# A change to a kernel

A Trainium2 kernel in Tile. Each change is traced through the code before it is run; then its result is given, and at the end why.

## The inputs

From the reference program:

~~~python
D_MODEL = 1024
BATCH = 1
SEQ = 1024
DEPTH = 1
DEC_BATCH = 1
DEC_SEQ = 32
PAST_LEN = 512
CHUNK = 64
MIX_WIDTH = D_MODEL
GLA_WIDTH = MIX_WIDTH // 2
GLA_HEADS = 4
GLA_DV = GLA_WIDTH // GLA_HEADS
GLA_DK = GLA_DV // 2
GLA_KEY_WIDTH = GLA_HEADS * GLA_DK
GLA_RANK = 16
GLA_GATE_TEMP = 16.0
GMLP_WIDTH = MIX_WIDTH - GLA_WIDTH
GMLP_GROUPS = 4
GMLP_GROUP_DIM = GMLP_WIDTH // GMLP_GROUPS
GMLP_CHUNK = 128
D_FF = 4 * D_MODEL
N_IN = 2 * GLA_KEY_WIDTH + 2 * GLA_WIDTH + GLA_RANK + 2 * GMLP_WIDTH
DN_ALPHA = (2 * DEPTH) ** 0.25
DN_BETA = (8 * DEPTH) ** -0.25
LN_EPS = 1e-5
RMS_EPS = 1e-6
kernel_name = "hybrid_gla_gmlp_streaming_encoder_step"
_first_inputs = setup_inputs
_narrow_inputs = setup_inputs
~~~

The reference program's inputs, by name, type and shape:

~~~text
x_prompt: float32 [1, 1024, 1024]
x_sample: float32 [1, 32, 1024]
state_gla: float32 [1, 1, 4, 64, 128]
c_prompt: float32 [1, 1024]
c_sample: float32 [1, 1024]
ln_in_g: float32 [1024]
ln_in_b: float32 [1024]
w_ada: float32 [1, 1024, 6144]
b_ada: float32 [1, 6144]
w_in: float32 [1, 1024, 2576]
w_gate2: float32 [1, 16, 256]
b_gate2: float32 [1, 256]
gla_norm_g: float32 [1, 128]
gmlp_ln_g: float32 [1, 512]
gmlp_ln_b: float32 [1, 512]
w_spatial: float32 [1, 4, 128, 128]
b_spatial: float32 [1, 4, 128]
w_o: float32 [1, 1024, 1024]
b_o: float32 [1, 1024]
ln1_g: float32 [1, 1024]
ln1_b: float32 [1, 1024]
w_up: float32 [1, 1024, 4096]
b_up: float32 [1, 4096]
w_down: float32 [1, 4096, 1024]
b_down: float32 [1, 1024]
ln2_g: float32 [1, 1024]
ln2_b: float32 [1, 1024]
~~~

## The kernel

This version passes the check below. Parts that the changes do not touch are left out, as marked.

~~~python
import math
from contextlib import ExitStack
import numpy as np
import concourse.bacc as _bacc
import concourse.bass as bass
import concourse.tile as tile
from concourse import mybir
from concourse.bass_utils import run_bass_kernel_spmd as _run
F32 = mybir.dt.float32
F32R = mybir.dt.float32r
U32 = mybir.dt.uint32
AF = mybir.ActivationFunctionType
ALU = mybir.AluOpType
AX = mybir.AxisListType
PSUM = bass.MemoryType.PSUM
DRAM = bass.MemoryType.DRAM
P = 128
D = 1024
T = 1056
KT = 8
ALPHA = 2.0 ** 0.25
LN_EPS = 1e-5
RMS_EPS = 1e-6
GCLAMP = -640.0
RSH = 2.0 ** -16
BLK = [(0, 384), (384, 384), (768, 288)]
WIN = [[(0, 128, 0), (128, 128, 0), (256, 128, 0)],
       [(0, 128, 0), (128, 128, 0), (256, 128, 0)],
       [(0, 128, 0), (128, 128, 0), (256, 32, 1)]]
SEG = [[(0, 384, 0)], [(0, 384, 0)], [(0, 256, 0), (256, 32, 1)]]
PV = {}
_o = 0
for _n, _w in (("c_p", 8), ("c_s", 8), ("b_ada", 48), ("ln_in_g", 8), ("ln_in_b", 8), ("b_o", 8),
               ("ln1_g", 8), ("ln1_b", 8), ("b_down", 8), ("b_up", 32), ("b_gate2", 2), ("gla_norm_g", 1)):
    PV[_n] = (_o, _w)
    _o += _w
NPV = _o
U_Q, U_K, U_R, U_ZU, U_V, U_ZV, U_O, U_UP, U_DN, U_ADA = 0, 2, 4, 8, 12, 16, 20, 28, 60, 92
NU = 92 + 48
class Order:
    def __init__(self):
        self.now = 0.0
        self.streams = []
    def add(self, gen, prio):
        s = [prio, self.now, gen, None]
        self.streams.append(s)
        self.streams.sort(key=lambda x: x[0])
        return s
    def run(self, until):
        while until in self.streams:
            best = None
            for s in self.streams:
                if s[3] is not None and not s[3]():
                    continue
                if s[1] <= self.now:
                    best = s
                    break
                if best is None or s[1] < best[1]:
                    best = s
            assert best is not None, "no stream can go on"
            self.now = max(self.now, best[1])
            best[3] = None
            try:
                r = next(best[2])
            except StopIteration:
                self.streams.remove(best)
                continue
            if callable(r):
                best[3] = r
            elif isinstance(r, float):
                best[1] = max(self.now, r)
            else:
                self.now += r[0]
                best[1] = self.now + r[1]
def cost(n):
    return max(n / 2.4, 106.0) + 2.0
def build(tc, io):
    nc = tc.nc
    V, S, G, PE, DM = nc.vector, nc.scalar, nc.gpsimd, nc.tensor, nc.sync
    order = Order()
    ctx = ExitStack()
    with ctx:
        ctx.enter_context(tc.manual_schedule(engines={mybir.EngineType.PE}))
        cst = ctx.enter_context(tc.tile_pool(name="cst", bufs=1))
        actp = ctx.enter_context(tc.tile_pool(name="actp", bufs=1))
        dram = ctx.enter_context(tc.tile_pool(name="dram", bufs=1, space=DRAM))
        sm = ctx.enter_context(tc.tile_pool(name="sm", bufs=4))
        wp = ctx.enter_context(tc.tile_pool(name="wp", bufs=1))
        cur = {}
        bufs_of = {"t1": 2, "tmp": 2}
        def mm():
            return cur["ps"].tile([P, 512], F32, tag="mm", name="mm", bufs=cur["mm"])
        pv = cst.tile([P, NPV], F32, name="pv")
        DM.dma_start(pv, io["pv"])
        ident = cst.tile([P, P], F32, name="ident")
        DM.dma_start(ident, io["ident"])
        mhalf = cst.tile([P, 1], F32, name="mhalf")
        V.memset(mhalf, -0.5)
        def col(name, k, n=1):
            o = PV[name][0]
            return pv[:, o + k:o + k + n]
        def colb(ap, w):
            return ap.rearrange("p (k o) -> p k o", o=1).to_broadcast([P, w, 2])
        def bc2(name, k=0, w=None):
            w = w or PV[name][1]
            return colb(col(name, k, w), w)
        def split(hl, st):
            S.copy(hl[:, 0], st)
            V.tensor_tensor(hl[:, 1], st, hl[:, 0].bitcast(F32), ALU.subtract)
        class Units:
            def __init__(self, us):
                self.us, self.raw, self.hl, self.i = us, [], [], 0
            def ahead(self, nl, ns):
                while len(self.raw) < min(nl, len(self.us)) or len(self.hl) < min(ns, len(self.us)):
                    if len(self.raw) - len(self.hl) < 2 and len(self.raw) < min(nl, len(self.us)):
                        st = wp.tile([P, 1024], F32, tag="wst", name="wst", bufs=2)
                        DM.dma_start(st, io["w"][self.us[len(self.raw)]])
                        self.raw.append(st)
                    else:
                        hl = wp.tile([P, 2, 1024], F32R, tag="whl", name="whl", bufs=3)
                        split(hl, self.raw[len(self.hl)])
                        self.hl.append(hl)
            def get(self, u, n=1):
                assert self.us[self.i] == u, (self.us[self.i], u)
                r0 = self.i
                self.i += n
                self.ahead(r0 + 5, r0 + 3)
                return self.hl[r0:self.i] if n > 1 else self.hl[r0]
        sc = cst.tile([P, KT, 32], F32, name="sc")
        V.memset(sc, 0.0)
        S.activation(sc[:, :, 0], col("c_p", 0, 8), AF.Silu)
        S.activation(sc[:, :, 1], col("c_s", 0, 8), AF.Silu)
        mod = cst.tile([P, 48, 2], F32, name="mod")
        def ada_half(pt, h, units):
            for k in range(KT):
                g = k % 4
                PE.matmul(pt[32 * g:32 * g + 32, 256 * h:256 * h + 256], sc[:, k],
                          units[k // 4][:, 256 * (k % 4):256 * (k % 4) + 256],
                          start=(k < 4), stop=(k >= 4), tile_position=(0, 32 * g))
        def ada_ev(pt, pool, bufs):
            ev = pool.tile([P, 512], F32, tag="ge", name="adaev", bufs=bufs)
            V.tensor_copy(ev, pt)
            return ev
        def ada_fin(ev, t0s):
            tp = mm()
            for t in range(4):
                PE.transpose(tp[:, 128 * t:128 * t + 128], ev[:, 128 * t:128 * t + 128], ident)
            tv = tp.rearrange("p (t g c) -> p t c g", t=4, g=4)
            for h, t0 in enumerate(t0s):
                dst = mod[:, t0:t0 + 2, :]
                V.tensor_reduce(dst, tv[:, 2 * h:2 * h + 2, 0:2, :], AX.X, ALU.add)
                V.tensor_tensor(dst, dst, bc2("b_ada", t0, 2), ALU.add)
        def modc(c, k=0, w=8):
            return mod[:, 8 * c + k:8 * c + k + w, :]
        def vec(name):
            return cst.tile([P, KT, 2], F32, name=name)
        def row_stats(src, n):
            st = sm.tile([P, 2, 6], F32, tag="bst", name="bst")
            for i, s_ in enumerate(src):
                V.bn_stats(st[:n, i], s_)
            mv = sm.tile([P, 2], F32, tag="mv", name="mv")
            V.bn_aggr(mv[:n], st[:n, :len(src)])
            rs = sm.tile([P, 1], F32, tag="rs", name="rs")
            G.tensor_scalar(rs[:n], mv[:n, 1:2], LN_EPS, None, ALU.add)
            G.tensor_tensor(rs[:n], rs[:n], mhalf[:n], ALU.pow)
            nb = sm.tile([P, 1], F32, tag="nb", name="nb")
            V.tensor_scalar(nb[:n], mv[:n, 0:1], rs[:n], -1.0, ALU.mult, ALU.mult)
            return rs, nb
        def turn(tiles, b, k):
            pt = mm()
            for (off, n, _), t in zip(WIN[b], tiles):
                PE.transpose(pt[:, off:off + n], t[:n, 128 * k:128 * k + 128], ident[:n, :n])
            return pt
        def split_affine(dst, pt, k, b, av, cv, tmp):
            for off, n, c in SEG[b]:
                V.tensor_scalar(tmp[:, off:off + n], pt[:, off:off + n], av[:, k, c:c + 1], cv[:, k, c:c + 1],
                                ALU.mult, ALU.add)
            for off, n, c in SEG[b]:
                S.activation(dst[:, 0, k, off:off + n], pt[:, off:off + n], AF.Identity,
                             scale=av[:, k, c:c + 1], bias=cv[:, k, c:c + 1])
            n = BLK[b][1]
            G.tensor_tensor(dst[:, 1, k, :n], tmp[:, :n], dst[:, 0, k, :n].bitcast(F32), ALU.subtract)
        PASS = ((0, 0), (0, 1), (1, 0))
        def fm_mm(pt, hl, act, n, korder, done):
            ks = list(korder)
            for i, k in enumerate(ks):
                for j, (a, b_) in enumerate(PASS):
                    PE.matmul(pt[:, :n], hl[:, a, 128 * k:128 * k + 128], act[:, b_, k, :n],
                              start=(i == 0 and j == 0), stop=(i == 7 and j == 2))
                if i % 2 == 1:
                    if i == 7:
                        done(pt)
                    yield 6 * cost(n), 0
        def fm_tile(hl, act, n, done, korder=range(KT)):
            yield from fm_mm(mm(), hl, act, n, korder, done)
        def tm_part(pt, hls, act, off, n, width, ks):
            per = 1024 // width
            for k in ks:
                hl, kk = hls[k // per], k % per
                for j, (a, b_) in enumerate(PASS):
                    PE.matmul(pt[:n, :width], act[:, a, k, off:off + n],
                              hl[:, b_, width * kk:width * kk + width],
                              start=(k == 0 and j == 0), stop=(k == 7 and j == 2))
        hT = [actp.tile([P, 2, KT, BLK[b][1]], F32R, tag=f"act{b}", name=f"hT{b}") for b in range(3)]
        mix = [None] * 3
        base = dram.tile([KT, P, T], F32, name="base")
        def proj_act(u0, ms, func, pool, tag):
            for m in ms:
                hl = wu.get(u0 + m)
                for b in range(3):
                    n = BLK[b][1]
                    def done(pt):
                        if func == AF.Gelu:
                            ge = pool.tile([P, 384], F32, tag=tag, name="gu", bufs=bufs_of[tag])
                            S.activation(ge[:, :n], pt[:, :n], func)
                            V.tensor_tensor(mix[b][:, 4 + m], mix[b][:, 4 + m], ge[:, :n], ALU.mult)
                        else:
                            S.activation(mix[b][:, m], pt[:, :n], func)
                    yield from fm_tile(hl, hT[b], n, done)
        a1, c1 = vec("a1"), vec("c1")
        ag, ab = cst.tile([P, KT], F32, name="ag"), cst.tile([P, KT], F32, name="ab")
        main_units = ([U_ZU + m for m in range(4)] + [U_R + m for m in range(4)]
# ... lines 223 to 229 left out
        with tc.tile_pool(name="pa", bufs=1, reuse_waits="tile") as pa, \
                tc.tile_pool(name="psa", bufs=1, space=PSUM, reuse_waits="tile") as psa:
            cur["ps"], cur["mm"] = psa, 8
            xs, at = {}, {}
            sent = [0.0]
            def loaded(key, nbytes):
                sent[0] = max(sent[0], order.now) + nbytes / 290.0
                at[key] = sent[0] + 3000.0
            def load_x(b, wi, t):
                off, n, _ = WIN[b][wi]
                s0 = BLK[b][0] + off
                DM.dma_start(t[:n], io["x"][s0:s0 + n])
                xs[b, wi] = t
                loaded(("x", b, wi), n * 4096)
            def x_tile():
                return pa.tile([P, D], F32, tag="x", name="x", bufs=5)
            def norm_x(b, wi):
                n, t = WIN[b][wi][1], xs[b, wi]
                rs, nb = row_stats([t[:n, 0:512], t[:n, 512:1024]], n)
                S.activation(t[:n], t[:n], AF.Identity, scale=rs[:n], bias=nb[:n])
            f0 = actp.tile([P, 3, 1024], F32, tag="fm0", name="st0")
            f1 = actp.tile([P, 3, 1024], F32, tag="fm1", name="st1")
            f2 = actp.tile([P, 2, 1024], F32, tag="fm2", name="st2")
            stage = [f0[:, i] for i in range(3)] + [f1[:, i] for i in range(3)] + [f2[:, i] for i in range(2)]
            for _ in range(3):
                t = wp.tile([P, 2, 1024], F32, tag="whl", name="wst2", bufs=3)
                stage += [t[:, 0], t[:, 1]]
            ua, zraw, zvw = [], [], []
            def load_ada(kp):
                r = []
                for i, (cb, j) in enumerate(((4 + kp, 0), (4 + kp, 1), (kp, 0), (kp, 1))):
                    if not stage:
                        f = actp.tile([P, 2, 1024], F32, tag="fm0", name="st3")
                        stage.extend([f[:, 0], f[:, 1]])
                    t = stage.pop(0)
                    DM.dma_start(t, io["w"][U_ADA + 2 * cb + j])
                    r.append(t)
                ua.append(r)
                loaded(("ada", kp), 4 * 524288)
            def load_zv(i):
                st = wp.tile([P, 1024], F32, tag="wst", name="wst", bufs=2)
                DM.dma_start(st, io["w"][U_ZV + i])
                zraw.append(st)
                loaded(("zv", i), 524288)
            load_x(0, 0, x_tile())
            load_ada(0)
            load_x(0, 1, x_tile())
            load_x(0, 2, x_tile())
            load_zv(0)
            load_ada(1)
            load_zv(1)
            load_x(1, 0, x_tile())
            load_ada(2)
            load_zv(2)
            load_x(1, 1, x_tile())
            load_ada(3)
            load_zv(3)
            wsT = pa.tile([P, 4, 128], F32, name="wsT")
            DM.dma_start(wsT, io["wsT"])
            tril = pa.tile([P, 128], F32, name="tril")
            DM.dma_start(tril, io["trilT"])
            gl_g = pa.tile([P, 512], F32, name="gl_g")
            gl_b = pa.tile([P, 512], F32, name="gl_b")
            DM.dma_start(gl_g, io["gmlp_g"].to_broadcast([P, 512]))
            DM.dma_start(gl_b, io["gmlp_b"].to_broadcast([P, 512]))
            bsp = pa.tile([P, 4, 128], F32, name="bsp")
            DM.dma_start(bsp, io["b_sp"].to_broadcast([P, 512]).rearrange("p (g i) -> p g i", g=4))
            loaded("consts", 10 * 131072)
            def x_late():
                yield lambda: adak[0] >= 3
                for a_, b_ in (((1, 2), (2, 0)), ((2, 1), (2, 2))):
                    t = wp.tile([P, 2, 1024], F32, tag="whl", name="xw", bufs=3)
                    load_x(*a_, t[:, 0])
                    load_x(*b_, t[:, 1])
            V.tensor_scalar(ag, col("ln_in_g", 0, 8), ALPHA, None, ALU.mult)
            V.tensor_scalar(ab, col("ln_in_b", 0, 8), ALPHA, None, ALU.mult)
            adak, hk, xn = [0], [0, 0, 0], {}
            def ada_first():
                for kp in range(4):
                    yield at["ada", kp]
                    pt = mm()
                    ada_half(pt, 0, ua[kp][0:2])
                    ada_half(pt, 1, ua[kp][2:4])
                    ev = ada_ev(pt, pa, 3)
                    yield 2050, 900
                    ada_fin(ev, (8 + 2 * kp, 2 * kp))
                    k = 2 * kp
                    r = slice(k, k + 2)
                    V.scalar_tensor_tensor(a1[:, r], modc(1, k, 2), 1.0, bc2("ln_in_g", k, 2), ALU.add, ALU.mult)
                    V.scalar_tensor_tensor(c1[:, r], modc(1, k, 2), 1.0, bc2("ln_in_b", k, 2), ALU.add, ALU.mult)
                    V.tensor_tensor(c1[:, r], c1[:, r], modc(0, k, 2), ALU.add)
                    yield 450, 0
                    adak[0] = kp + 1
            def x_rows():
                for b in range(3):
                    for wi in range(3):
                        yield lambda: ("x", b, wi) in at
                        yield at["x", b, wi]
                        norm_x(b, wi)
                        yield 0, 500
                        xn[b, wi] = 1
            def zv_split():
                for i in range(4):
                    yield at["zv", i]
                    hl = pa.tile([P, 2, 1024], F32R, tag="zvw", name="zvw", bufs=4)
                    split(hl, zraw[i])
                    zvw.append(hl)
                yield at["consts"]
                V.tensor_tensor(wsT, wsT, tril.rearrange("p (o i) -> p o i", o=1).to_broadcast([P, 4, 128]), ALU.mult)
            def to_h():
                for b in range(3):
                    yield lambda: all((b, wi) in xn for wi in range(3))
                    n_ = BLK[b][1]
                    if b:
                        yield 0, 2500
                    for k in range(KT):
                        yield lambda: adak[0] > k // 2
                        pt = turn([xs[b, wi] for wi in range(3)], b, k)
                        tmp = pa.tile([P, 384], F32, tag="t1", name="t1", bufs=2)
                        split_affine(hT[b], pt, k, b, a1, c1, tmp)
                        bs = pa.tile([P, 384], F32, tag="bs", name="bs", bufs=2)
                        S.activation(bs[:, :n_], pt[:, :n_], AF.Identity, scale=ag[:, k:k + 1], bias=ab[:, k:k + 1])
                        DM.dma_start(base[k, :, BLK[b][0]:BLK[b][0] + n_], bs[:, :n_])
                        yield 3 * 110, 900
                        hk[b] = k + 1
            mixed = [0]
            def mix_tiles():
                if not mixed[0]:
                    mixed[0] = 1
                    mix[:] = [actp.tile([P, KT, BLK[b][1]], F32, tag=f"fm{b}", name=f"mix{b}") for b in range(3)]
            def zv_rows(pt, b, off, n, c):
                ge = pa.tile([P, 512], F32, tag="ge", name="ge", bufs=3)
                S.activation(ge[:n], pt[:n], AF.Gelu)
                rs, nb = row_stats([ge[:n]], n)
                V.tensor_scalar(ge[:n], ge[:n], rs[:n], nb[:n], ALU.mult, ALU.add)
                G.tensor_tensor(ge[:n], ge[:n], gl_g[:n], ALU.mult)
                V.tensor_tensor(ge[:n], ge[:n], gl_b[:n], ALU.add)
                if c:
                    DM.dma_start(io["v_s"], ge[:n])
                return ge
            def zv_mix(ge, b, off, n):
                mix_tiles()
                sp = mm()
                for g in range(4):
                    PE.matmul(sp[:, 128 * g:128 * g + n], ge[:n, 128 * g:128 * g + 128], wsT[:n, g, :n],
                              start=True, stop=True)
                V.tensor_tensor(mix[b][:, 4:8, off:off + n],
                                sp.rearrange("p (g i) -> p g i", g=4)[:, :, :n], bsp[:, :, :n], ALU.add)
            spat = [0]
            def zv_tail(pt, b, wi):
                off, n, c = WIN[b][wi]
                ge = zv_rows(pt, b, off, n, c)
                yield 0, 7000
                zv_mix(ge, b, off, n)
                yield 900, 0
                spat[0] += 1
            def zv_main():
                zp = [mm() for _ in range(3)]
                for k in range(KT):
                    yield lambda: hk[0] > k and len(zvw) > k // 2
                    if k % 2 == 0:
                        yield 0, 1000
                    for wi in range(3):
                        tm_part(zp[wi], zvw, hT[0], 128 * wi, 128, 512, (k,))
                        if k == 7:
                            order.add(zv_tail(zp[wi], 0, wi), 1)
                        yield 3 * cost(512), 0
                for b in (1, 2):
                    for wi, (off, n, c) in enumerate(WIN[b]):
                        pt = mm()
                        for k in range(0, KT, 2):
                            yield lambda: hk[b] > k + 1
                            tm_part(pt, zvw, hT[b], off, n, 512, (k, k + 1))
                            if k == 6:
                                order.add(zv_tail(pt, b, wi), 1)
                            yield 6 * cost(512), 0
                yield lambda: spat[0] >= 7
                yield from proj_act(U_ZU, (0,), AF.Gelu, pa, "t1")
                yield lambda: spat[0] == 9
            def prefetch():
                yield lambda: hk[2] == 8
                wu.ahead(2, 2)
            m = order.add(zv_main(), 5)
            order.add(x_rows(), -2)
            order.add(ada_first(), -1)
            order.add(x_late(), -1)
            order.add(zv_split(), 0)
            order.add(to_h(), 2)
            order.add(prefetch(), 3)
            order.run(m)
            mix_tiles()
        with tc.tile_pool(name="pb", bufs=1, reuse_waits="tile") as pb, \
                tc.tile_pool(name="psb", bufs=1, space=PSUM, reuse_waits="tile") as psb:
            cur["ps"], cur["mm"] = psb, 4
            wgl = pb.tile([P, KT, 16], F32, name="wgl")
            wg2 = pb.tile([96, 256], F32, name="wg2")
            wgr = pb.tile([P, KT, 32], F32R, name="wgr")
            msk = pb.tile([P, 4, 32], U32, name="msk")
            ones = pb.tile([P, P], F32, name="ones")
            cb_ = pb.tile([P, 3], F32, name="cb")
            glr = pb.tile([96, 384], F32, name="glr")
            att_t = [pb.tile([P, 2, 128], F32, name=f"att{i}") for i in range(2)]
            cmp_t = [pb.tile([P, 2, 32], F32, name=f"cmp{i}") for i in range(2)]
            DM.dma_start(wgl, io["w_glr"])
            DM.dma_start(wg2, io["w_g2"])
            DM.dma_start(msk, io["msk"])
            def consts_b():
                V.tensor_copy(wgr[:, :, 0:16], wgl)
                V.tensor_tensor(wgr[:, :, 16:32], wgl, wgr[:, :, 0:16].bitcast(F32), ALU.subtract)
                G.memset(ones, 1.0)
                G.memset(cb_[:, 0:1], 1.0)
                G.memset(cb_[:, 1:2], RMS_EPS * RSH)
                G.memset(cb_[:, 2:3], 0.5 * math.log(RSH))
                for t in att_t + cmp_t:
                    G.memset(t, 0.0)
            exp_set = []
            def act(*a, **k):
                with tc.issue_after(exp_set[0]):
                    S.activation(*a, **k)
            class Pair:
                def __init__(self, p):
                    self.p = p
                    self.q, self.k, self.v, self.b, self.dd = [], [], [], [], []
                    self.st = [pb.tile([P, 128], F32, name=f"st{p}{c}") for c in range(2)]
                    DM.dma_start(self.st[1], io["state"][128 * p:128 * p + 128])
                    self.elem = 0
                    self.out = 0
                    self.normed = 0
            prs = [Pair(0), Pair(1)]
            def tmp384(name):
                return pb.tile([P, 384], F32, tag="tmp", name=name, bufs=2)
            def proj_glr():
                for b in range(3):
                    n = BLK[b][1]
                    pt = mm()
                    for k in range(KT):
                        for j in range(2):
                            PE.matmul(pt[:32, :n], wgr[:, k], hT[b][:, j, k, :n], start=(k == 0 and j == 0),
                                      stop=(k == 7 and j == 1))
                    V.tensor_copy(glr[32 * b:32 * b + 32, :n], pt[:32, :n])
                    yield 16 * cost(n), 0
            def proj_qk(pr, which):
                lst = getattr(pr, which)
                hl = wu.get((U_Q if which == "q" else U_K) + pr.p)
                for b in range(3):
                    n = BLK[b][1]
                    if pr.p and b > 0:
                        yield lambda: prs[0].elem >= 3 * b
                    def done(pt):
                        t = pb.tile([P, 384], F32, tag=which, name=which, bufs=4)
                        if which == "q":
                            S.mul(t[:, :n], pt[:, :n], 0.125)
                        else:
                            S.copy(t[:, :n], pt[:, :n])
                        lst.append(t)
                    yield from fm_tile(hl, hT[b], n, done)
            def proj_v(pr):
                hls = wu.get(U_V + 2 * pr.p, 2)
                for b in range(3):
                    for wi, (off, n, c) in enumerate(WIN[b]):
                        if pr.p:
                            yield lambda: prs[0].out > 3 * b + wi
                        pt = mm()
                        for ks in ((0, 1, 2, 3), (4, 5, 6, 7)):
                            tm_part(pt, hls, hT[b], off, n, 256, ks)
                            if ks[0]:
                                t = pb.tile([P, 256], F32, tag="v", name="v", bufs=9)
                                S.copy(t[:n], pt[:n, :256])
                                pr.v.append(t)
                            yield 12 * cost(256), 0
            def gate(pr):
                p = pr.p
                for b in range(3):
                    n = BLK[b][1]
                    yield lambda: prs[0].elem + prs[1].elem >= 3 * (3 * p + b - 1)
                    pt = mm()
                    r = slice(32 * b, 32 * b + 32)
                    PE.matmul(pt[:, :n], wg2[r, 128 * p:128 * p + 128], glr[r, :n], start=True, stop=True,
                              tile_position=(32 * b, 0))
                    e = tmp384("e")
                    bg = col("b_gate2", p)
                    S.activation(e[:, :n], pt[:, :n], AF.Abs, bias=bg)
                    act(e[:, :n], e[:, :n], AF.Exp, scale=-1.0)
                    act(e[:, :n], e[:, :n], AF.Ln, bias=cb_[:, 0:1])
                    g = tmp384("g")
                    V.tensor_scalar(g[:, :n], pt[:, :n], bg, 0.0, ALU.add, ALU.min)
                    V.tensor_tensor(g[:, :n], g[:, :n], e[:, :n], ALU.subtract)
                    bb = pb.tile([P, 384], F32, tag="b", name="b", bufs=4)
                    for off, w, _ in WIN[b]:
                        V.tensor_tensor_scan(bb[:, off:off + w], ones[:, :w], g[:, off:off + w], 0.0, ALU.mult, ALU.add)
                    dd = pb.tile([P, 2, 384], F32, tag="dd", name="dd", bufs=2)
# ... lines 521 to 527 left out
                    G.tensor_scalar(dd[:, 1, :n], dd[:, 0, :n], -1.0, None, ALU.mult)
                    pr.b.append(bb)
                    pr.dd.append(dd)
                    yield 4 * cost(n), 0
            R16 = 1.0 / 16.0
            LV = (64, 32, 16, 8, 4)
            def elem(pr, b, wi):
                off, w, _ = WIN[b][wi]
                cs = slice(off, off + w)
                q, k, bb, dd = pr.q[b][:, cs], pr.k[b][:, cs], pr.b[b][:, cs], pr.dd[b][:, :, cs]
                l0 = 0 if w == 128 else 2
                z = pb.tile([P, 5, 128], F32, tag="z", name="z", bufs=2)
                x = pb.tile([P, 4, 128], F32, tag="xx", name="xx", bufs=2)
                el = pb.tile([P, 1], F32, tag="el", name="el", bufs=2)
                last = bb[:, w - 1:w]
                G.tensor_tensor(x[:, 2, :w], last.to_broadcast([P, w]), bb, ALU.subtract)
                zs = [z[:, i, :w].rearrange("p (n h s) -> p n h s", h=2, s=LV[i]) for i in range(5) if i >= l0]
                hv = lambda t, s: t.rearrange("p (n h s) -> p n h s", h=2, s=s)
                for i in range(l0, 5):
                    s = LV[i]
                    zz, bv, nn = zs[i - l0], hv(bb, s), w // (2 * s)
                    pvt = bv[:, :, 0, s - 1:s].to_broadcast([P, nn, s])
                    G.tensor_tensor(zz[:, :, 1], bv[:, :, 1], pvt, ALU.subtract)
                    G.tensor_tensor(zz[:, :, 0], pvt, bv[:, :, 0], ALU.subtract)
                act(x[:, 0:2, :w], dd, AF.Exp, scale=R16)
                act(x[:, 2, :w], x[:, 2, :w], AF.Exp, scale=R16)
                act(x[:, 3, :w], bb, AF.Exp, scale=R16)
                act(el, last, AF.Exp, scale=R16)
                act(z[:, l0:5, :w], z[:, l0:5, :w], AF.Exp, scale=R16)
                V.tensor_tensor(x[:, 0, :w], x[:, 0, :w], q, ALU.mult)
                V.tensor_tensor(x[:, 1, :w], x[:, 1, :w], k, ALU.mult)
# ... lines 559 to 565 left out
                pr.elem += 1
                return z, x, el
            wcount = [0]
            def gram(pr, b, wi, zx):
# ... lines 570 to 574 left out
                gt = psb.tile([P, 2, 512], F32, tag="g", name="gt", bufs=1)
                for hd in range(2):
                    r = slice(64 * hd, 64 * hd + 64)
                    for li in range(4):
                        kz, qz = (z[:, li + 2], z[:, li + 2]) if li < 3 else (x[:, 1], x[:, 0])
                        for g in range(w // 32):
                            cs = slice(32 * g, 32 * g + 32)
                            PE.matmul(gt[32 * g:32 * g + 32, hd, 32 * li:32 * li + 32], kz[r, cs], qz[r, cs],
                                      start=True, stop=True, tile_position=(64 * hd, 32 * g))
                    if w == 128:
                        PE.matmul(gt[0:64, hd, 128:192], z[r, 0, 0:64], z[r, 0, 64:128],
                                  start=True, stop=True, tile_position=(64 * hd, 0))
                        for g in range(2):
                            o2 = 64 * g
                            PE.matmul(gt[o2:o2 + 32, hd, 192:224], z[r, 1, o2:o2 + 32], z[r, 1, o2 + 32:o2 + 64],
                                      start=True, stop=True, tile_position=(64 * hd, o2))
                kt = mm()
                PE.transpose(kt[:w, :128], x[:, 2, :w], ident)
                ks = pb.tile([P, 128], F32, tag="ks", name="ks", bufs=2)
                S.copy(ks[:w], kt[:w, :128])
                for li in range(4):
                    V.copy_predicated(cmp[:w], msk[:w, li:li + 1, :].to_broadcast([w, 2, 32]),
                                      gt[:w, :, 32 * li:32 * li + 32])
                if w == 128:
# ... lines 599 to 602 left out
                for g in range(w // 32):
                    V.tensor_copy(att[32 * g:32 * g + 32, :, 32 * g:32 * g + 32], cmp[32 * g:32 * g + 32])
                return att, ks
            def outp(pr, b, wi, zx, ak, o):
                off, w, c = WIN[b][wi]
# ... lines 608 to 610 left out
                st = pr.st[c]
                first = (c == 0 and b == 0 and wi == 0)
                ds = mm()
                for hd in range(2):
                    PE.matmul(ds[64 * hd:64 * hd + 64, :128], ks[:w, 64 * hd:64 * hd + 64],
                              vt[:w, 128 * hd:128 * hd + 128], start=True, stop=True, tile_position=(0, 64 * hd))
                for hd in range(2):
                    ov = o[hd][:, off:off + w]
                    r = slice(64 * hd, 64 * hd + 64)
                    if not first:
                        PE.matmul(ov, st[r], x[r, 3, :w], start=True, stop=False, tile_position=(64 * hd, 0))
# ... lines 622 to 624 left out
                else:
                    V.scalar_tensor_tensor(st, st, el, ds[:, :128], ALU.mult, ALU.add)
                if c == 1 or (b == 2 and wi == 1):
                    DM.dma_start(io["st_s" if c else "st_p"][128 * pr.p:128 * pr.p + 128], st)
                pr.out += 1
            def gla_norm(pr, b, obs):
                n = BLK[b][1]
                sqs = []
                for hd in range(2):
                    sq = pb.tile([P, 384], F32, tag="sq", name="sq", bufs=3)
                    S.activation(sq[:, :n], obs[hd][:, :n], AF.Square)
                    sqs.append(sq)
                yield 0, 1500
                for hd in range(2):
                    ob, sq = obs[hd], sqs[hd]
                    ms = mm()
                    PE.matmul(ms[:, :n], ones, sq[:, :n], start=True, stop=True)
                    act(sq[:, :n], ms[:, :n], AF.Ln, scale=RSH / 128, bias=cb_[:, 1:2])
                    act(sq[:, :n], sq[:, :n], AF.Exp, scale=-0.5, bias=cb_[:, 2:3])
                    mx = mix[b][:, 2 * pr.p + hd]
                    nw = pb.tile([P, 384], F32, tag="sq", name="nw", bufs=3)
# ... lines 646 to 650 left out
                    V.scalar_tensor_tensor(mx, ob[:, :n], col("gla_norm_g", 0), mx, ALU.mult, ALU.mult)
                    yield 4 * cost(n), 0
                yield 0, 2000
                pr.normed += 1
            def gla(pr):
                nxt = None
                for b in range(3):
                    o = [psb.tile([P, 512], F32, tag="o", name="o", bufs=2) for _ in range(2)]
                    for wi in range(3):
# ... lines 660 to 673 left out
                        if wi == 2:
                            n = BLK[b][1]
                            obs = []
                            for hd in range(2):
                                ob = pb.tile([P, 384], F32, tag="ob", name="ob", bufs=2)
# ... lines 679 to 684 left out
            def ada_stream():
                for i in range(8):
                    cb = (8, 10, 16, 18, 12, 14, 20, 22)[i]
                    pt = mm()
                    for h in range(2):
                        us = []
                        for j in range(2):
                            t = pb.tile([P, 1024], F32, tag="wad", name="wad", bufs=2)
# ... lines 693 to 704 left out
            ag1 = cst.tile([P, KT], F32, name="ag1")
            def mod_vectors():
                V.tensor_scalar(G1, modc(2), 1.0, None, ALU.add)
                V.tensor_tensor(gb1, G1, bc2("b_o"), ALU.mult)
                V.scalar_tensor_tensor(a2, modc(4), 1.0, bc2("ln1_g"), ALU.add, ALU.mult)
                V.scalar_tensor_tensor(c2, modc(4), 1.0, bc2("ln1_b"), ALU.add, ALU.mult)
                V.tensor_tensor(c2, c2, modc(3), ALU.add)
                V.tensor_scalar(G2, modc(5), 1.0, None, ALU.add)
                V.tensor_tensor(c3, G2, bc2("b_down"), ALU.mult)
                V.scalar_tensor_tensor(c3, bc2("ln1_b"), ALPHA, c3, ALU.mult, ALU.add)
                V.tensor_scalar(ag1, col("ln1_g", 0, 8), ALPHA, None, ALU.mult)
            mhl, y = [None] * 3, [None] * 3
            KO = (4, 5, 6, 7, 0, 1, 2, 3)
            def mix_split(b):
                yield lambda: prs[1].normed > b
                t = actp.tile([P, 2, KT, BLK[b][1]], F32R, tag=f"act{b}", name=f"mhl{b}")
                for k in KO:
                    S.copy(t[:, 0, k], mix[b][:, k])
                    V.tensor_tensor(t[:, 1, k], mix[b][:, k], t[:, 0, k].bitcast(F32), ALU.subtract)
                    yield 0, 500
                mhl[b] = t
                y[b] = actp.tile([P, KT, BLK[b][1]], F32, tag=f"fm{b}", name=f"y{b}")
            def out_proj(b, pool):
                yield lambda: mhl[b] is not None
                s0, n = BLK[b]
                for m in range(KT):
                    hl = wu.get(U_O + m)
                    bt = pool.tile([P, 384], F32, tag="tmp", name="bt", bufs=bufs_of["tmp"])
                    DM.dma_start(bt[:, :n], base[m, :, s0:s0 + n])
                    def done(pt):
                        for off, w, c in SEG[b]:
                            S.activation(y[b][:, m, off:off + w], pt[:, off:off + w], AF.Identity,
                                         scale=G1[:, m, c:c + 1], bias=gb1[:, m, c:c + 1])
                        G.tensor_tensor(y[b][:, m], y[b][:, m], bt[:, :n], ALU.add)
# ... lines 739 to 764 left out
        with tc.tile_pool(name="pd", bufs=1, reuse_waits="tile") as pd, \
                tc.tile_pool(name="psd", bufs=1, space=PSUM, reuse_waits="tile") as psd:
# ... lines 767 to 769 left out
            def to_rows(src, off, n):
                pts = []
                for hf in range(2):
                    pt = mm()
                    for kk in range(4):
                        PE.transpose(pt[:n, 128 * kk:128 * kk + 128], src[:, 4 * hf + kk, off:off + n], ident)
                    pts.append(pt)
                rs, nb = row_stats([pt[:n] for pt in pts], n)
                t = pd.tile([P, D], F32, tag="row", name="row", bufs=4)
                for hf in range(2):
                    S.activation(t[:n, 512 * hf:512 * hf + 512], pts[hf][:n], AF.Identity, scale=rs[:n], bias=nb[:n])
                return t
            def norm1(b):
# ... lines 783 to 787 left out
                h2b = actp.tile([P, 2, KT, BLK[b][1]], F32R, tag=f"act{b}", name=f"h2{b}")
                accb = actp.tile([P, KT, BLK[b][1]], F32, tag=f"fm{b}", name=f"acc{b}")
                for k in range(KT):
                    pt = turn(tl, b, k)
                    tmp = pd.tile([P, 384], F32, tag="tmp", name="t2", bufs=3)
# ... lines 793 to 799 left out
            def up_tile(hl, m, f, b):
                s0, n = BLK[b]
                def done(pt):
                    t = pd.tile([P, 384], F32, tag="tmp", name="rl", bufs=3)
                    S.activation(t[:, :n], pt[:, :n], AF.Relu, bias=col("b_up", m))
                    V.tensor_tensor(t[:, :n], t[:, :n], t[:, :n], ALU.mult)
                    S.copy(f[:, 0, s0:s0 + n], t[:, :n])
                    V.tensor_tensor(f[:, 1, s0:s0 + n], t[:, :n], f[:, 0, s0:s0 + n].bitcast(F32), ALU.subtract)
                yield lambda: h2[b] is not None
                yield from fm_tile(hl, h2[b], n, done)
            def new_f():
                return pd.tile([P, 2, T], F32R, tag="f", name="f", bufs=6)
            def up(m, fs):
                hl = wu.get(U_UP + m)
                f = new_f()
                for b in range(3):
                    yield from up_tile(hl, m, f, b)
                fs.append(f)
            def down(g, dp, fs, bs):
                hl = wu.get(U_DN + 4 * g + dp)
                for b in bs:
# ... lines 821 to 834 left out
            def norm2(b):
                for off, n, c in WIN[b]:
                    t = to_rows(acc[b], off, n)
                    V.tensor_tensor(t[:n], t[:n], rows["g"][:n], ALU.mult)
                    G.tensor_tensor(t[:n], t[:n], rows["b"][:n], ALU.add)
                    s0 = BLK[b][0] + off
                    DM.dma_start(io["y_s"] if c else io["y_p"][s0:s0 + n], t[:n])
                    yield 900, 1000
            def main_d():
# ... lines 844 to 858 left out
                for g in range(7):
# ... lines 860 to 867 left out
                    if g == 5:
                        for n in "gb":
                            rows[n] = pd.tile([P, D], F32, tag="row", name="l2" + n, bufs=4)
# ... lines 871 to 879 left out
def _np(a):
    return np.asarray(a)
# ... lines 882 to 884 left out
    def fm(w):
        m = w.shape[1] // 128
        return w.reshape(8, 128, m, 128).transpose(2, 1, 0, 3).reshape(m, 128, 1024)
    def tm(w, width):
        j, per = w.shape[1] // width, 1024 // width
        return w.reshape(8 // per, per, 128, j, width).transpose(3, 0, 2, 1, 4).reshape(-1, 128, 1024)
# ... lines 891 to 895 left out
def _pv(i):
    cols = []
    for n, (_, w) in PV.items():
        a = _np(i[{"c_p": "c_prompt", "c_s": "c_sample"}.get(n, n)]).reshape(w, 128)
        cols.append(a.T)
    return np.ascontiguousarray(np.concatenate(cols, 1))
def _masks():
    j = np.arange(128)[:, None] % 32
    t = np.arange(32)[None, :]
    m = np.zeros((128, 4, 32), np.uint32)
    for li, s in enumerate((16, 8, 4)):
        m[:, li] = (j // (2 * s) == t // (2 * s)) & (j % (2 * s) < s) & (t % (2 * s) >= s)
    m[:, 3] = (j // 4 == t // 4) & (j <= t)
    return m
def kernel(**i):
# ... lines 911 to 932 left out
    io, arrays = {}, {}
    for n, a in ins.items():
        arrays[f"in_{n}_dram"] = a
        io[n] = nc.dram_tensor(f"in_{n}_dram", a.shape, mybir.dt.from_np(a.dtype), kind="ExternalInput").ap()
    for k, (n, s) in enumerate(outs.items()):
        io[n] = nc.dram_tensor(f"out_{k}_dram", s, F32, kind="ExternalOutput").ap()
# ... lines 939 to 945 left out
~~~

## The check

Each version is built for the chip and then run in the instruction-level simulator with its race detector on. The run must end, and the outputs must be finite and agree with the reference within bounds. A version can fail by a data race, a semaphore race, a deadlock, NaN or inf, wrong values, a read of memory that it has not written, or a refusal by the build. The simulator fills memory that was never written with NaN and refuses most reads of bytes that still belong to an earlier tile. Tile gives a tile its slot at its first write; tiles of one tag take their slots in the order in which the code first writes them, while other ready work may be reordered; a deadlock over slots is found when the kernel is built. The race detector takes semaphore waits and drains, with what follows from them, as order. Queue order serves between TensorE's matmuls and transposes, except in the row-tile case below; on another engine it does not order a compute instruction's write after an earlier compute instruction's read, whatever the distance. It also counts as data races, when nothing orders them, two engines on one PSUM bank and 32-partition quadrant, reads included; two matmuls from different row tiles of one tiling mode into one bank and quadrant; and two Pool instructions in which different Q7 cores both read or both write the same 16 partitions, the cores being counted from each operand's start partition. A wait on an engine's compute instruction covers its earlier compute instructions. Most reads of SBUF or PSUM bytes last written under another tensor's name are refused, padding included.

## Change 1, to the kernel above

~~~diff
--- before.py
+++ after.py
@@ -271,87 +271,66 @@
                 DM.dma_start(st, io["w"][U_ZV + i])
                 zraw.append(st)
                 loaded(("zv", i), 524288)
-            load_x(0, 0, x_tile())
+            for wi in range(3):
+                load_x(0, wi, x_tile())
             load_ada(0)
-            load_x(0, 1, x_tile())
-            load_x(0, 2, x_tile())
             load_zv(0)
             load_ada(1)
             load_zv(1)
+            load_ada(2)
             load_x(1, 0, x_tile())
-            load_ada(2)
             load_zv(2)
+            load_ada(3)
             load_x(1, 1, x_tile())
-            load_ada(3)
             load_zv(3)
             wsT = pa.tile([P, 4, 128], F32, name="wsT")
-            DM.dma_start(wsT, io["wsT"])
             tril = pa.tile([P, 128], F32, name="tril")
-            DM.dma_start(tril, io["trilT"])
             gl_g = pa.tile([P, 512], F32, name="gl_g")
             gl_b = pa.tile([P, 512], F32, name="gl_b")
-            DM.dma_start(gl_g, io["gmlp_g"].to_broadcast([P, 512]))
-            DM.dma_start(gl_b, io["gmlp_b"].to_broadcast([P, 512]))
             bsp = pa.tile([P, 4, 128], F32, name="bsp")
-            DM.dma_start(bsp, io["b_sp"].to_broadcast([P, 512]).rearrange("p (g i) -> p g i", g=4))
-            loaded("consts", 10 * 131072)
-            def x_late():
-                yield lambda: adak[0] >= 3
-                for a_, b_ in (((1, 2), (2, 0)), ((2, 1), (2, 2))):
+            def load_late():
+                for i, (a_, b_) in enumerate((((1, 2), (2, 0)), ((2, 1), (2, 2)))):
                     t = wp.tile([P, 2, 1024], F32, tag="whl", name="xw", bufs=3)
                     load_x(*a_, t[:, 0])
+                    if i == 0:
+                        DM.dma_start(gl_g, io["gmlp_g"].to_broadcast([P, 512]))
+                        DM.dma_start(gl_b, io["gmlp_b"].to_broadcast([P, 512]))
+                        DM.dma_start(wsT, io["wsT"])
+                        DM.dma_start(tril, io["trilT"])
+                        DM.dma_start(bsp, io["b_sp"].to_broadcast([P, 512]).rearrange("p (g i) -> p g i", g=4))
                     load_x(*b_, t[:, 1])
             V.tensor_scalar(ag, col("ln_in_g", 0, 8), ALPHA, None, ALU.mult)
             V.tensor_scalar(ab, col("ln_in_b", 0, 8), ALPHA, None, ALU.mult)
-            adak, hk, xn = [0], [0, 0, 0], {}
-            def ada_first():
-                for kp in range(4):
-                    yield at["ada", kp]
-                    pt = mm()
-                    ada_half(pt, 0, ua[kp][0:2])
-                    ada_half(pt, 1, ua[kp][2:4])
-                    ev = ada_ev(pt, pa, 3)
-                    yield 2050, 900
-                    ada_fin(ev, (8 + 2 * kp, 2 * kp))
-                    k = 2 * kp
-                    r = slice(k, k + 2)
-                    V.scalar_tensor_tensor(a1[:, r], modc(1, k, 2), 1.0, bc2("ln_in_g", k, 2), ALU.add, ALU.mult)
-                    V.scalar_tensor_tensor(c1[:, r], modc(1, k, 2), 1.0, bc2("ln_in_b", k, 2), ALU.add, ALU.mult)
-                    V.tensor_tensor(c1[:, r], c1[:, r], modc(0, k, 2), ALU.add)
-                    yield 450, 0
-                    adak[0] = kp + 1
-            def x_rows():
-                for b in range(3):
-                    for wi in range(3):
-                        yield lambda: ("x", b, wi) in at
-                        yield at["x", b, wi]
-                        norm_x(b, wi)
-                        yield 0, 500
-                        xn[b, wi] = 1
-            def zv_split():
-                for i in range(4):
-                    yield at["zv", i]
-                    hl = pa.tile([P, 2, 1024], F32R, tag="zvw", name="zvw", bufs=4)
-                    split(hl, zraw[i])
-                    zvw.append(hl)
-                yield at["consts"]
-                V.tensor_tensor(wsT, wsT, tril.rearrange("p (o i) -> p o i", o=1).to_broadcast([P, 4, 128]), ALU.mult)
-            def to_h():
-                for b in range(3):
-                    yield lambda: all((b, wi) in xn for wi in range(3))
-                    n_ = BLK[b][1]
-                    if b:
-                        yield 0, 2500
-                    for k in range(KT):
-                        yield lambda: adak[0] > k // 2
-                        pt = turn([xs[b, wi] for wi in range(3)], b, k)
-                        tmp = pa.tile([P, 384], F32, tag="t1", name="t1", bufs=2)
-                        split_affine(hT[b], pt, k, b, a1, c1, tmp)
-                        bs = pa.tile([P, 384], F32, tag="bs", name="bs", bufs=2)
-                        S.activation(bs[:, :n_], pt[:, :n_], AF.Identity, scale=ag[:, k:k + 1], bias=ab[:, k:k + 1])
-                        DM.dma_start(base[k, :, BLK[b][0]:BLK[b][0] + n_], bs[:, :n_])
-                        yield 3 * 110, 900
-                        hk[b] = k + 1
+            hk = [0, 0, 0]
+            def ada_first(kp):
+                pt = mm()
+                ada_half(pt, 0, ua[kp][0:2])
+                ada_half(pt, 1, ua[kp][2:4])
+                return ada_ev(pt, pa, 3)
+            def ada_first2(kp, ev):
+                ada_fin(ev, (8 + 2 * kp, 2 * kp))
+                k = 2 * kp
+                r = slice(k, k + 2)
+                V.scalar_tensor_tensor(a1[:, r], modc(1, k, 2), 1.0, bc2("ln_in_g", k, 2), ALU.add, ALU.mult)
+                V.scalar_tensor_tensor(c1[:, r], modc(1, k, 2), 1.0, bc2("ln_in_b", k, 2), ALU.add, ALU.mult)
+                V.tensor_tensor(c1[:, r], c1[:, r], modc(0, k, 2), ALU.add)
+            def split_zv(i):
+                hl = pa.tile([P, 2, 1024], F32R, tag="zvw", name="zvw", bufs=4)
+                split(hl, zraw[i])
+                zvw.append(hl)
+            def to_h(b, k):
+                n_ = BLK[b][1]
+                pt = turn([xs[b, wi] for wi in range(3)], b, k)
+                tmp = pa.tile([P, 384], F32, tag="t1", name="t1", bufs=2)
+                split_affine(hT[b], pt, k, b, a1, c1, tmp)
+                bs = pa.tile([P, 384], F32, tag="bs", name="bs", bufs=2)
+                S.activation(bs[:, :n_], pt[:, :n_], AF.Identity, scale=ag[:, k:k + 1], bias=ab[:, k:k + 1])
+                DM.dma_start(base[k, :, BLK[b][0]:BLK[b][0] + n_], bs[:, :n_])
+            def to_h_stream(b):
+                for k in range(KT):
+                    to_h(b, k)
+                    yield 3 * 110, 900
+                    hk[b] = k + 1
             mixed = [0]
             def mix_tiles():
                 if not mixed[0]:
@@ -385,17 +364,44 @@
                 spat[0] += 1
             def zv_main():
                 zp = [mm() for _ in range(3)]
-                for k in range(KT):
-                    yield lambda: hk[0] > k and len(zvw) > k // 2
-                    if k % 2 == 0:
-                        yield 0, 1000
-                    for wi in range(3):
+                def zv0(k, wis=range(3)):
+                    for wi in wis:
                         tm_part(zp[wi], zvw, hT[0], 128 * wi, 128, 512, (k,))
-                        if k == 7:
-                            order.add(zv_tail(zp[wi], 0, wi), 1)
-                        yield 3 * cost(512), 0
+                for wi in range(3):
+                    norm_x(0, wi)
+                ev = ada_first(0)
+                to_h(0, 0)
+                split_zv(0)
+                ada_first2(0, ev)
+                to_h(0, 1)
+                for kp in range(1, 4):
+                    ev = ada_first(kp)
+                    split_zv(kp)
+                    zv0(2 * kp - 2)
+                    ada_first2(kp, ev)
+                    if kp == 3:
+                        load_late()
+                    to_h(0, 2 * kp)
+                    zv0(2 * kp - 1)
+                    to_h(0, 2 * kp + 1)
+                    if kp > 1:
+                        norm_x(1, kp - 2)
+                norm_x(1, 2)
+                V.tensor_tensor(wsT, wsT, tril.rearrange("p (o i) -> p o i", o=1).to_broadcast([P, 4, 128]), ALU.mult)
+                zv0(6)
+                order.now = 45000.0
+                order.add(to_h_stream(1), 2)
+                for wi in range(3):
+                    zv0(7, (wi,))
+                    order.add(zv_tail(zp[wi], 0, wi), 1)
+                    yield 3 * cost(512), 0
                 for b in (1, 2):
+                    if b == 1:
+                        for wi in range(3):
+                            norm_x(2, wi)
                     for wi, (off, n, c) in enumerate(WIN[b]):
+                        if b == 1 and wi == 1:
+                            order.add(to_h_stream(2), 2)
                         pt = mm()
                         for k in range(0, KT, 2):
                             yield lambda: hk[b] > k + 1
@@ -410,11 +416,6 @@
                 yield lambda: hk[2] == 8
                 wu.ahead(2, 2)
             m = order.add(zv_main(), 5)
-            order.add(x_rows(), -2)
-            order.add(ada_first(), -1)
-            order.add(x_late(), -1)
-            order.add(zv_split(), 0)
-            order.add(to_h(), 2)
             order.add(prefetch(), 3)
             order.run(m)
             mix_tiles()
~~~

### Trace

1. The diff, hunk by hunk.
   - Load order: x(0,0..2) first, then ada 0, zv 0, ada 1, zv 1, ada 2, x(1,0), zv 2, ada 3, x(1,1), zv 3. Tags `x` (5), `wst` (2), `fm0..2`, `whl` (3).
   - Constants: the DMAs of `wsT`, `tril`, `gl_g`, `gl_b`, `bsp` move into `load_late`. `x_late` becomes `load_late`, with two `xw` tiles of tag `whl`.
   - `ada_first` is split into `ada_first(kp)` (matmuls, evacuation to `ev`) and `ada_first2(kp, ev)` (transposes, `mod`, `a1`, `c1`). `adak`, `xn` and their waits go.
   - `x_rows`, `zv_split`, `to_h` become direct calls or `to_h_stream`.
   - `zv_main` now issues block 0 in a fixed order, sets `order.now`, and adds `to_h_stream(1)` and `to_h_stream(2)`.
   - Five `order.add` lines go; `prefetch` stays.

2. Staging slots. `stage` holds 3+3+2 slices of fm0, fm1, fm2, then 6 halves of three `whl` tiles: 14. Each `load_ada` pops 4. kp=0 takes f0[0..2] and f1[0]. kp=1 takes f1[1], f1[2], f2[0], f2[1]. kp=2 takes both halves of `whl` tiles 0 and 1. kp=3 takes tile 2, then `st3`, a new tile of tag `fm0`. `st3` needs f0 released, which follows the kp=0 matmuls. These are the first PE work in `zv_main` and depend on nothing from kp=3, so no cycle forms.

3. Tag `x`: five `x_tile()` calls, (0,0), (0,1), (0,2), (1,0), (1,1), in five slots. The late windows use `xw`: xw0 needs `whl` tile 0 free, xw1 tile 1. Both are last read by the kp=2 matmuls. `load_late()` runs at `kp == 3`, after `ada_first(2)` and `ada_first(3)` in PE order, so the slots come free. Tag `wst`: zv 2 needs the first raw tile read by `split_zv(0)`, zv 3 needs `split_zv(1)`; neither split depends on PE work. This place closes too.

4. Do all rows exist before they are normalised? `norm_x(0, wi)` uses `xs` set before `zv_main`. At kp=2 it is `norm_x(1, 0)`, at kp=3 `norm_x(1, 1)`, then `norm_x(1, 2)`, whose `xs` entry comes from `load_late` in the kp=3 trip. `norm_x(2, 0..2)` follow at b=1. `to_h_stream(1)` is added after all of block 1 is normalised, `to_h_stream(2)` at b=1, wi=1, after the three of block 2. Every window has its load and its norm first.

5. The removed `hk[0]` and `len(zvw)` waits. `zv0(k)` reads `hT[0]` slice k and `zvw[k // 2]`, since `per` = 1024/512 = 2. Trip kp=1: `zvw` has length 2; `zv0(0)` needs `to_h(0,0)`, and `zv0(1)` needs `to_h(0,1)`, both earlier. Trip kp=2: `zv0(2)` and `zv0(3)` follow `to_h(0,2)` and `to_h(0,3)`. Trip kp=3: `zv0(4)`, `zv0(5)`, likewise. After the loop come `zv0(6)` and `zv0(7, (wi,))`, after `to_h(0,6)`, `to_h(0,7)` and `split_zv(3)`. Start is at k=0, j=0 and stop at k=7, j=2, and each `zp` tile has a bank of its own, so other starts do not clear its bits.

6. The removed `adak` wait. The old `to_h` had `yield lambda: adak[0] > k // 2` before each k, so that `a1[:, k]` and `c1[:, k]` had been written. Which line does that now? The writers are in `ada_first2`: `V.scalar_tensor_tensor(a1[:, r], ...)` and two writes of `c1[:, r]`, r = 2kp..2kp+1. For kp=1..3, `ada_first2(kp, ev)` stands before `to_h(0, 2 * kp)` and `to_h(0, 2 * kp + 1)`: pairs (2,3), (4,5), (6,7) are covered.
   For kp=0 the text is `ev = ada_first(0)`, `to_h(0, 0)`, `split_zv(0)`, `ada_first2(0, ev)`, `to_h(0, 1)`. `to_h(0, 1)` comes after the writers. `to_h(0, 0)` comes before them.

7. Following `to_h(0, 0)`: `split_affine(hT[b], pt, k, b, a1, c1, tmp)` runs with k=0, b=0, and SEG[0] = [(0, 384, 0)]. It issues `V.tensor_scalar(tmp[:, 0:384], pt[:, 0:384], a1[:, 0, 0:1], c1[:, 0, 0:1], ...)` and an `S.activation` with the same columns as scale and bias. Has anything written them? `a1, c1 = vec("a1"), vec("c1")` only makes tiles of `cst`; there is no memset in `vec`. `ada_first(0)` merely fills PSUM and `ev`. `ag` and `ab` do have writers beforehand, but they serve only `bs`. Lines 223 to 229 are left out; they sit right after `main_units`, and no printed line there writes `a1`.

8. Can the dependency tracking mend this? It records accesses in the order of the code: the two reads come first, the kp=0 writes later. The edge between them is therefore write after read, which holds the writes behind the reads. Reordering of ready work cannot put the correct values in first. The read also precedes the first write of the whole tile, the event that gives `a1` and `c1` their slots. The fault holds on every schedule.

9. What would follow from the values. If the read were let through, `hT[0]` slice 0 would be NaN from memory never written, and this would reach `zp` through `zv0(0)`. The read of unwritten bytes itself is met before that.

10. Remaining places. The constants: `wsT` and `tril` are loaded at kp=3 and multiplied after the loop. `gl_g`, `gl_b` and `bsp` are read in `zv_tail`, later still. `order.now = 45000.0` changes only the order of emission. `prefetch` waits for `hk[2] == 8`, which `to_h_stream(2)` reaches, and block 2 of `zv_main` waits on the same counter. Banks: three `zp` tiles plus one `pt` and one `tp` at a time fit in 8 slots. No second fault is found in these places. `main_b` and the other partly left out functions are untouched.

11. Weighing. The only finding is `to_h(0, 0)` ahead of `ada_first2(0, ev)`: column 0 of `a1` and `c1` is read before anything writes these tiles. It is certain and comes early in the kernel. The forecast is a failure by a read of memory that was never written; NaN further on is the alternative form of the same fault, and a refusal while building a less likely one.

Verdict before the run: it reads memory that it has not written, or goes out of bounds (chance of passing: 3 in 100).

### Result

The version read memory that it had not written, or went out of bounds.

~~~text
RuntimeError: Attempt to read data for sbuf tensor a1_86 (id: 14) accessed memory that's uninitialized
~~~

## Trying a fix

Step 6 found this fault, and step 7 followed it to the tile `a1` of the message: `to_h(0, 0)` reads its column 0 before `ada_first2(0, ev)` writes it. `c1` has the same slip. The repair must put that writer ahead of the reader; moving the one call cures both.

~~~diff
--- before.py
+++ after.py
@@ -371,7 +371,7 @@
                     norm_x(0, wi)
                 ev = ada_first(0)
-                to_h(0, 0)
                 split_zv(0)
                 ada_first2(0, ev)
+                to_h(0, 0)
                 to_h(0, 1)
                 for kp in range(1, 4):
~~~

Columns 0 and 1 of `a1` and `c1` are now written before either is read, as the later trips already do for theirs. `zv0(0)` still follows `to_h(0, 0)`. No tile is added, and the PE order gains no dependency on later work. The remaining risk is a second fault that the early stop hid; the printed counts close, so a pass is likely. Chance of passing: 90 in 100.

The patched version passed the check.

The run confirms that the order of the one call was the fault and that no fault this check detects lay behind it; the version was not run on a chip. The patch cures it. It gives up the transposes of `to_h(0, 0)` between the matmuls of `ada_first(0)` and the transposes of `ada_first2(0, ev)`. They need neither `a1` nor `c1`, so `turn` could be called early and only the rest of `to_h` later.

## Why change 1 failed

The deciding rule comes from the code and Tile's way of working: dependencies follow code order, so a write that the code issues later is held behind the read and cannot supply it. In the first kernel `yield lambda: adak[0] > k // 2` protected these lines, since it made `to_h` come after the writes.

On a chip the values would most likely be wrong too (not run). By the code, slice 0 of `hT[0]` would be scaled and shifted with whatever bytes SBUF held, and `zv0(0)` and the later projections would carry it on.

The trace in hindsight. Step 6 decided it by setting the order of the writers of `a1` and `c1` against each `to_h` call, and step 7 followed the operands into `split_affine`. Step 7 touched the left-out lines 223 to 229; the message confirms that nothing there had written the bytes of `a1` that were read. The patched version keeps the load order, `load_late` and the `norm_x` order, so the doubts closed in steps 2 to 4 stay closed under this check.

To carry over. When waits such as `adak[0] > k // 2` are replaced by a hand-written issue order, list the writer of every operand of each moved call, scale and bias columns included, and check that it stands earlier in the code, starting with the hand-placed first trip.
